# A change to a kernel

A Trainium2 kernel in Tile. Each change is traced through the code before it is run; then its result is given, and at the end why.

## The inputs

From the reference program:

~~~python
D_MODEL = 1024
BATCH = 1
SEQ = 1024
DEPTH = 1
D_MIX = 1024
HG_HEADS = 4
HG_KDIM = 128
HG_VDIM = 128
HG_WIDTH = HG_HEADS * HG_VDIM
HG_CHUNK = 64
SW_HEADS = 4
SW_HDIM = 64
SW_WIDTH = SW_HEADS * SW_HDIM
SW_PATTERNS = ((128, 1), (512, 4), (2048, 16))
SW_BLOCK = 128
RK_HEADS = 4
RK_HDIM = 64
RK_WIDTH = RK_HEADS * RK_HDIM
RK_DECAY_LORA = 64
RK_AAA_LORA = 64
RK_MV_LORA = 32
RK_GATE_LORA = 128
RK_GN_EPS = 64e-5
HG_IN = 4 * HG_WIDTH
SW_IN = 3 * SW_WIDTH
RK_IN = 3 * RK_WIDTH + RK_DECAY_LORA + RK_AAA_LORA + RK_GATE_LORA
N_IN = HG_IN + SW_IN + RK_IN
D_FF = 2816
CONV_W = 3
PLE_DIM = 256
NORM_EPS = 1e-6
kernel_name = 'hymba_style_hgrn2_dilated_rwkv7_hybrid'
~~~

The reference program's inputs, by name, type and shape:

~~~text
x: float32 [1, 1024, 1024]
p: float32 [1, 1, 1024, 256]
w_in: float32 [1, 1024, 3840]
w_out: float32 [1, 1024, 1024]
norm_mix_g: float32 [1, 1024]
norm_ffn_g: float32 [1, 1024]
norm_ple_g: float32 [1, 1024]
final_norm_g: float32 [1024]
hgrn_lower_bounds: float32 [1, 512]
hgrn_gnorm_g: float32 [1, 512]
rwkv_mu: float32 [1, 1024]
rwkv_w0: float32 [1, 256]
rwkv_w2: float32 [1, 64, 256]
rwkv_a0: float32 [1, 256]
rwkv_a2: float32 [1, 64, 256]
rwkv_g2: float32 [1, 128, 256]
rwkv_k_k: float32 [1, 256]
rwkv_k_a: float32 [1, 256]
rwkv_r_k: float32 [1, 4, 64]
rwkv_ln_w: float32 [1, 256]
rwkv_ln_b: float32 [1, 256]
rwkv_v0: float32 [0, 256]
rwkv_v1: float32 [0, 256, 32]
rwkv_v2: float32 [0, 32, 256]
ffn_up: float32 [1, 1024, 5632]
ffn_conv_w: float32 [1, 3, 5632]
ffn_conv_b: float32 [1, 5632]
ffn_down: float32 [1, 2816, 1024]
ple_proj: float32 [1, 256, 1024]
ple_gate: float32 [1, 1024, 1024]
~~~

## The kernel

This version passes the check below. Parts that the changes do not touch are left out, as marked.

~~~python
import math
from contextlib import ExitStack
from itertools import chain
import numpy as np
import concourse.bass as bass
import concourse.tile as tile
from concourse import mybir
F32 = mybir.dt.float32
F32R = mybir.dt.float32r
U8 = mybir.dt.uint8
AF = mybir.ActivationFunctionType
ALU = mybir.AluOpType
AX = mybir.AxisListType
PSUM = bass.MemoryType.PSUM
P = 128
T = 1024
HT = 512
ND = 8
NFF = 22
EPS = 1e-6
GN_EPS = 64e-5
EXP_M05 = math.exp(-0.5)
PC_MIX, PC_FFN, PC_PLE, PC_FIN = 0, 8, 16, 24
PC_LB, PC_GN, PC_MU = 32, 36, 40
PC_W0, PC_A0, PC_KK, PC_KA, PC_RK, PC_LNW, PC_LNB = 48, 50, 52, 54, 56, 58, 60
PC_CW, PC_CB = 62, 62 + 132
PC_LORA = PC_CB + 44
PC_G2 = PC_LORA + 256
NPC = PC_G2 + 256
CC_ID, CC_BONE, CC_MSK, CC_I64 = 0, 128, 256, 384
NC0 = CC_HG = 448
NCC = CC_HG + 12 * 64
def shape_constants():
# ... lines 34 to 37 left out
    same = (pp // 64) == (ff // 64)
# ... lines 39 to 52 left out
    return c, sw
def interleave(order, streams):
    live = dict(streams)
    while live:
        for s in order:
            if s in live and next(live[s], STOP) is STOP:
                del live[s]
def handover(a, b, steps=14):
    for _ in range(steps):
        next(a)
        yield
    for i, _ in enumerate(b):
        if i == 1:
            for _ in a:
                yield
        yield
STOP = object()
class Trunk:
    def __init__(self, tc, a, out, dbg=None, stop=None):
        self.tc, self.nc, self.a, self.out = tc, tc.nc, a, out
        self.dbg = dbg or {}
        self.stop = stop
        self.uid = 0
    def nm(self, s):
        self.uid += 1
        return f"{s}_{self.uid}"
    def load_w(self, src):
        nc = self.nc
        raw = self.wpool.tile([P, 1024], F32, tag="wraw", name=self.nm("wraw"), bufs=2)
        nc.sync.dma_start(raw, src)
        return self.split_w(raw)
    WB = 6
    def split2(self, src, eng):
        nc = self.nc
        hi = self.wpool.tile([P, HT], F32R, tag="whi", name=self.nm("whi"), bufs=self.WB)
        self.cast = nc.scalar.copy(hi, src).ins
        lo = self.wpool.tile([P, HT], F32R, tag="wlo", name=self.nm("wlo"), bufs=self.WB)
        eng.tensor_tensor(lo, src, hi.bitcast(F32), ALU.subtract)
        return hi, lo
    def split_w(self, raw):
        parts = []
        for b in (0, 1):
            self.uid += 1
            parts.append(self.split2(raw[:, b * HT:(b + 1) * HT], self.nc.gpsimd if self.uid % 2 else self.nc.vector))
        def w(k):
            hi, lo = parts[k // 4]
            s = slice((k % 4) * P, (k % 4 + 1) * P)
            return hi[:, s], lo[:, s]
        return w
    def mm3(self, ps, w, x, first, last, halves=(0, 1)):
        nc = self.nc
        (wh, wl), (xh, xl) = w, x
        for hf in halves:
            nc.tensor.matmul(ps[hf], wh, xh[hf], start=first, stop=False)
        for hf in halves:
            nc.tensor.matmul(ps[hf], wh, xl[hf], start=False, stop=False)
        for hf in halves:
            nc.tensor.matmul(ps[hf], wl, xh[hf], start=False, stop=last)
    def dense(self, ps, w, X, ks, halves=(0, 1)):
        ks = list(range(ks)) if isinstance(ks, int) else ks
        for k in ks:
            self.mm3(ps, w(k), X[k], k == ks[0], k == ks[-1], halves)
    def xall(self):
        X = [({}, {}) for _ in range(ND)]
        for h in (1, 0):
            for k in range(ND):
                X[k][0][h] = self.xpool[h].tile([P, HT], F32R, tag=f"xh{k}", name=self.nm("xh"), bufs=1)
                X[k][1][h] = self.xpool[h].tile([P, HT], F32R, tag=f"xl{k}", name=self.nm("xl"), bufs=1)
        return X
    def split_x(self, dst, hf, src, alt=0):
        nc = self.nc
        hi, lo = dst
        nc.scalar.copy(hi[hf], src)
        eng = nc.gpsimd if alt else nc.vector
        eng.tensor_tensor(lo[hf], src, hi[hf].bitcast(F32), ALU.subtract)
    def rstd_bcast(self, acc, scale, eps, mxp):
        nc = self.nc
        ps, pb = mxp if isinstance(mxp, (tuple, list)) else (mxp.tile([P, n], F32, tag="mx", name=self.nm("ps_ss")) for n in (4, HT))
        return self.rstd_spread(self.rstd(ps, (acc,), scale, eps), pb)
    def rstd(self, ps, accs, scale=1.0 / 1024, eps=EPS, wait=False):
        steps = self.rstd_steps(ps, accs, scale, eps)
        return steps if wait else list(steps)[-1]
    def rstd_steps(self, ps, accs, scale, eps):
        nc = self.nc
        for i, acc in enumerate(accs):
# ... lines 138 to 143 left out
            if i == 0:
                r = self.spool.tile([P, n], F32, tag="rst", name=self.nm("rst"), bufs=2)
# ... lines 146 to 148 left out
        r2 = self.spool.tile([P, n], F32, tag="rst2", name=self.nm("rst2"), bufs=2)
        nc.gpsimd.tensor_tensor(r2, r, self.mhalf[:, :n], ALU.pow)
        yield r2
    def rstd_spread(self, r2, pb):
        nc = self.nc
        for tb in range(r2.shape[1]):
            nc.tensor.matmul(pb[:, tb * P:(tb + 1) * P], r2[:, tb:tb + 1].broadcast_to([P, P]), self.ident,
                             start=True, stop=True, is_transpose=True)
        return pb
    def spread2(self, pb, r, n):
        for tb in range(n):
            for h in (0, 1):
                self.nc.tensor.matmul(pb[64 * h:64 * h + 64, tb * P:(tb + 1) * P],
                                      r[:, 2 * tb + h:2 * tb + h + 1].broadcast_to([P, 64]), self.ident,
                                      start=True, stop=True)
    def sq_acc(self, acc, src, first):
        nc = self.nc
        if first:
            nc.scalar.activation(acc, src, AF.Square)
        else:
            t = self.spool.tile([P, HT], F32, tag="sqt", name=self.nm("sqt"), bufs=2)
            nc.scalar.activation(t, src, AF.Square)
            nc.vector.tensor_tensor(acc, acc, t, ALU.add)
    def norm_apply(self, pb, h, g0, hf, X, pool=None):
        nc = self.nc
        for k in range(ND):
            t = (pool or self.spool).tile([P, HT], F32, tag="sqt", name=self.nm("nrm"), bufs=4 if pool else 2)
            nc.vector.scalar_tensor_tensor(t, h(k), self.par[:, g0 + k:g0 + k + 1], pb, ALU.mult, ALU.mult)
            self.split_x(X[k], hf, t, alt=k % 2)
    def build(self):
        tc, nc = self.tc, self.nc
        with ExitStack() as st:
            e = st.enter_context
            self.cpool = e(tc.tile_pool(name="const", bufs=1))
            self.spool = e(tc.tile_pool(name="small", bufs=2))
            self.wpool = e(tc.tile_pool(name="w", bufs=2))
            self.zpool = e(tc.tile_pool(name="z", bufs=1, space=bass.MemoryType.DRAM))
# ... lines 186 to 192 left out
            with tc.tile_pool(name="keep", bufs=1) as keep:
# ... lines 194 to 196 left out
            e(self.pool("edge", side="right")).tile([P, 40], F32, name="edge")
# ... lines 198 to 206 left out
            for n, ks in (("p6", range(4)), ("p5", range(4, ND))):
                self.TX[n] = [[self.xpool[1].tile([P, HT], F32R, tag=f"x{c}{k}", name=f"t{n}{c}{k}", bufs=1) for c in "hl"]
# ... lines 209 to 217 left out
    def pool(self, name, **kw):
        return self.tc.tile_pool(name=name, reuse_waits="tile", **{"bufs": 1, **kw})
    def slot(self, s):
        return self.slots.tile([P, T], F32, tag="slot", name=self.nm(s), bufs=self.NSLOT)
    def setup(self):
        nc = self.nc
        cp = self.cpool
        self.par = cp.tile([P, NPC], F32, name="par")
        self.cst = cp.tile([P, NC0], F32, name="cst")
# ... lines 227 to 229 left out
        self.id64 = self.cst[:, CC_I64:CC_I64 + 64]
        self.cmask = cp.tile([P, NCC - NC0], U8, name="cmask")
        few = cp.tile([P, 8], F32, name="few")
        self.zero, self.ones, self.bone2 = few[:, 0:1], few[:, 1:2], few[:, 2:4]
        nc.vector.memset(few, 0.0)
        nc.vector.memset(self.ones, 1.0)
        nc.vector.memset(self.bone2[0:64, 0:1], 1.0)
        nc.vector.memset(self.bone2[64:128, 1:2], 1.0)
        self.mhalf = cp.tile([P, 16], F32, name="mhalf")
        nc.vector.memset(self.mhalf, -0.5)
        self.omm = cp.tile([P, 8], F32, name="omm")
    def load_params(self):
        nc = self.nc
        nc.sync.dma_start(self.cst, self.a["cst"][:, :NC0])
        nc.gpsimd.dma_start(self.par[:, PC_LORA:], self.a["par"][:, PC_LORA:])
        nc.gpsimd.tensor_scalar(self.omm, self.par[:, PC_MU:PC_MU + 8], -1.0, 1.0, ALU.mult, ALU.add)
    def load_masks(self, tp):
        t = tp.tile([P, NCC - NC0], F32, name="ctmp")
        self.nc.gpsimd.dma_start(t, self.a["cst"][:, NC0:])
        self.nc.gpsimd.tensor_copy(self.cmask, t)
    def hgmask(self, l):
        return self.cmask[:, l * 64:(l + 1) * 64]
    def proj(self, j):
        ps = self.early.pop(j, None)
        if ps is None:
            w = self.load_w(self.a["w_in"][j])
            ps = self.dps.tile([P, T], F32, tag="dp", name=self.nm("dp"))
            self.dense({0: ps[:, :HT], 1: ps[:, HT:]}, w, self.X, ND)
        return ps
    def scale(self, ps, r):
        self.nc.vector.tensor_tensor(ps, ps, r, ALU.mult)
    def phase_mix(self):
        nc, tc = self.nc, self.tc
        self.mix_norm()
        with tc.tile_pool(name="slots", bufs=1) as slots:
            self.slots, self.NSLOT = slots, 8
            self.rwkv()
        self.O, self.done = None, []
        for p in (0, 1):
            self.o_split(6 + p)
        with tc.tile_pool(name="hg", bufs=1) as slots, tc.tile_pool(name="sw", bufs=1) as sp:
            self.slots, self.NSLOT = slots, 11
            self.hgrn_setup()
            self.sp = sp
            self.swmask = sp.tile([P, T], F32, name="swmask")
            nc.scalar.dma_start(self.swmask, self.a["swm"])
            A = handover(self.hgrn_head(0), self.hgrn_head(2))
            B = handover(self.hgrn_head(1), self.hgrn_head(3))
            order = ["C", "A"] + ["M"] * 24
            for r in range(36):
                order += "C" * (r in self.TURNS) + "A" + "B" * (r > 5) + "F" * (r % 2 and r < 16)
            interleave(order, {"A": A, "B": B, "C": self.swa(sp), "F": self.project_late(self.rest), "M": self.more})
    TURNS = [i * 33 // 22 for i in range(1, 23)]
    def mix_norm(self):
        nc = self.nc
        X = self.xall()
        self.X = X
        self.R = self.keep.tile([P, T], F32, name="rstd")
        g = self.par[:, PC_MIX:PC_MIX + ND]
        halves = [slice(hf * HT, (hf + 1) * HT) for hf in (0, 1)]
        self.ps0 = ExitStack()
        ps0 = self.ps0.enter_context(self.pool("ps0", space=PSUM))
        with self.tc.tile_pool(name="st", bufs=1) as sp:
            dummy = sp.tile([P, 1], F32, name="dummy")
            nc.scalar.activation(dummy, self.ones, AF.Square)
            nc.sync.dma_start(self.par[:, :PC_LORA], self.a["par"][:, :PC_LORA])
            xs = [[sp.tile([P, 2, HT], F32, name=f"x{k}_{hf}") for k in range(4)] for hf in (0, 1)]
            xT = self.a["xT"].rearrange("(a two) p t -> a p two t", two=2)
            raws = {}
            for hf, sl in enumerate(halves):
                raws[hf] = self.wpool.tile([P, 1024], F32, tag="wraw", name=self.nm("wraw"), bufs=2)
                nc.sync.dma_start(raws[hf], self.a["w_in"][hf])
                for k in range(4):
                    nc.sync.dma_start(xs[hf][k], xT[k][:, :, sl])
            self.load_params()
            w = {j: self.split_w(raws[j]) for j in (0, 1)}
            self.early = {j: self.dps.tile([P, T], F32, tag="dp", name=self.nm("dp")) for j in (0, 1)}
            self.early[2] = ps0.tile([P, T], F32, name="dp2")
            for hf, sl in enumerate(halves):
                acc = sp.tile([P, HT], F32, tag="sacc", name=self.nm("acc"), bufs=2)
                for k in range(ND):
                    x = xs[hf][k // 2][:, k % 2, :]
                    hi, lo = X[k][0][hf], X[k][1][hf]
                    nc.scalar.activation(hi, x, AF.Copy, scale=g[:, k:k + 1])
                    nc.vector.scalar_tensor_tensor(lo, x, g[:, k:k + 1], hi.bitcast(F32), ALU.mult, ALU.subtract)
                    for j in (0, 1):
                        self.mm3({hf: self.early[j][:, sl]}, w[j](k), X[k], k == 0, k == ND - 1, (hf,))
                    t = sp.tile([P, HT], F32, tag="ssq", name=self.nm("ssq"), bufs=4) if k else acc
                    nc.scalar.activation(t, x, AF.Square)
                    if k:
                        nc.vector.tensor_tensor(acc, acc, t, ALU.add)
                pb = self.rstd_bcast(acc, 1.0 / 1024, EPS, [ps0.tile([P, n], F32, tag="n", name=self.nm("ps_ss"), bufs=2)
                                                            for n in (4, HT)])
                nc.scalar.copy(self.R[:, sl], pb)
                if hf == 0:
                    w[2] = self.load_w(self.a["w_in"][2])
                self.dense({hf: self.early[2][:, sl]}, w[2], X, ND, halves=(hf,))
    def project_rest(self, js):
        nc = self.nc
        w = None
        for i, j in enumerate(js):
            w = w or self.load_w(self.a["w_in"][j])
            ps = self.dps.tile([P, T], F32, tag="dp", name=self.nm("dp"))
            nxt = None
            for k in range(ND):
                self.mm3({0: ps[:, :HT], 1: ps[:, HT:]}, w(k), self.X[k], k == 0, k == ND - 1)
                if k == 3 and i + 1 < len(js):
                    nxt = self.load_w(self.a["w_in"][js[i + 1]])
                if k < ND - 1:
                    yield
            w = nxt
            t = self.keep.tile([P, T], F32, tag="zst", name=self.nm("zst"), bufs=2)
            kind = (j - 8) % 4 if j < 24 else 2
            parts = [(t, ps, self.R)]
            if j < 24 and kind < 3:
                parts = [(t[:, :HT], ps[:, HT:][:, ::-1], self.R[:, HT:][:, ::-1]), (t[:, HT:], ps[:, :HT], self.R[:, :HT])]
            for part in parts:
                self.finish(kind, *part)
            d = self.zpool.tile([P, T], F32, tag=f"z{j}", name=f"z{j}")
            nc.sync.dma_start(d, t)
            self.z[j] = d
            yield
    def finish(self, kind, dst, src, r):
        if kind == 2:
            self.nc.vector.tensor_tensor(dst, src, r, ALU.mult)
        else:
            self.scale(src, r)
            self.nc.scalar.activation(dst, src, AF.Sigmoid)
        if kind in (1, 3):
            self.nc.vector.tensor_tensor(dst, dst, src, ALU.mult)
    def project_late(self, js):
        nc = self.nc
        for j in js:
            w = self.load_w(self.a["w_in"][j])
            t = self.keep.tile([P, T], F32, tag="zst", name=self.nm("zst"), bufs=2)
            d = self.zpool.tile([P, T], F32, tag=f"z{j}", name=f"z{j}")
            kind = (j - 8) % 4 if j < 24 else 2
            turn = j < 24 and kind < 3
            for hf in (0, 1):
                ps = self.mxp.tile([P, HT], F32, tag="mx", name=self.nm("zp"))
                self.dense({hf: ps}, w, self.X, ND, halves=(hf,))
                dst = slice((hf ^ turn) * HT, ((hf ^ turn) + 1) * HT)
                r = self.R[:, hf * HT:(hf + 1) * HT]
                self.finish(kind, t[:, dst], *((ps[:, ::-1], r[:, ::-1]) if turn and hf else (ps, r)))
                nc.sync.dma_start(d[:, dst], t[:, dst])
                if hf:
                    self.z[j] = d
                yield
        self.O = self.xall()
        for k in self.done:
            self.o_split(k)
    def zload(self, j, pool_slot, eng=None):
        t = pool_slot("zl")
        (eng or self.nc.sync).dma_start(t, self.z[j])
        return t
    def mix_in(self, j, ti, name, slot=None):
        nc = self.nc
        ps = self.proj(j)
        self.scale(ps, self.R)
        t = (slot or self.slot)(name)
        nc.scalar.activation(t, ps, AF.Copy, scale=self.omm[:, ti:ti + 1])
        nc.vector.scalar_tensor_tensor(t[:, 1:], ps[:, :T - 1], self.par[:, PC_MU + ti:PC_MU + ti + 1],
                                       t[:, 1:], ALU.mult, ALU.add)
        return t
    def rwkv(self):
        nc, tc = self.nc, self.tc
        lt = self.mix_in(0, 6, "lora")
        nc.scalar.activation(lt[0:64, :], lt[0:64, :], AF.Tanh)
        sg = self.mix_in(1, 7, "sg")
        nc.scalar.activation(sg, sg, AF.Sigmoid)
        self.z = {}
        js = iter((*range(8, 16), 24, 25, 26, 16, 17, 20, 21, 19, 23, 27, 28, 29, 18, 22))
        for p in (0, 1):
            d = {}
            with tc.tile_pool(name=f"pre{p}", bufs=1) as tp:
                self.rwkv_prep(p, tp, lt, d)
                self.rwkv_inverse(p, tp, d)
            lead, n = self.FILL[p]
            fill = self.project_rest([next(js) for _ in range(n)])
            for _ in range(8 * lead):
                next(fill)
            with tc.tile_pool(name=f"rk{p}", bufs=1) as rp:
                self.rwkv_main(p, rp, sg, d, fill)
            self.rwkv_norm(p, sg, d, 1, fill, 6 - 3 * p)
            if p == 0:
                for _ in fill:
                    pass
        self.rest, self.more = list(js), fill
    FILL = (5, 10), (4, 9)
    def rwkv_prep(self, p, tp, lt, d):
        nc, par = self.nc, self.par
        def tr(name):
            return tp.tile([P, T], F32, tag="tr", name=self.nm(name), bufs=8)
        def col(c):
            return par[:, c + p:c + p + 1]
        k = self.mix_in(2 + 3 * p, 2 + p, "k", tr)
        if p == 0:
            self.load_masks(tp)
            self.ps0.close()
            self.mxp = self.psm.enter_context(self.pool("mx", bufs=4, space=PSUM))
        mxp = self.mxp
        sq = tr("kksq")
        nc.scalar.activation(sq, k, AF.Square, scale=col(PC_KK))
        pss = mxp.tile([P, 16], F32, tag="mx", name=self.nm("kks"))
        for tb in range(8):
            nc.tensor.matmul(pss[:, 2 * tb:2 * tb + 2], sq[:, tb * P:(tb + 1) * P], self.bone2, start=True, stop=True)
        r1 = self.spool.tile([P, 16], F32, tag="kr1", name=self.nm("kr1"), bufs=1)
        nc.vector.tensor_scalar(r1, pss, 1e-24, None, ALU.max)
        r2 = self.spool.tile([P, 16], F32, tag="kr2", name=self.nm("kr2"), bufs=1)
        nc.gpsimd.tensor_tensor(r2, r1, self.mhalf, ALU.pow)
        w, a = tr("w"), tr("a")
        for hf in (0, 1):
            sl = slice(hf * HT, (hf + 1) * HT)
            ps = mxp.tile([P, HT], F32, tag="mx", name=self.nm("lo"))
            nc.tensor.matmul(ps, par[0:64, PC_LORA + p * P:PC_LORA + (p + 1) * P], lt[0:64, sl], start=True, stop=True)
            nc.scalar.activation(w[:, sl], ps, AF.Sigmoid, bias=col(PC_W0))
            ps = mxp.tile([P, HT], F32, tag="mx", name=self.nm("lo"))
            nc.tensor.matmul(ps, par[64:128, PC_LORA + p * P:PC_LORA + (p + 1) * P], lt[64:128, sl], start=True, stop=True)
            nc.scalar.activation(a[:, sl], ps, AF.Sigmoid, bias=col(PC_A0))
        nc.scalar.activation(w, w, AF.Exp, scale=-EXP_M05)
        dz = tr("dz")
        w3 = w.rearrange("p (c i) -> p c i", i=64)
        dz3 = dz.rearrange("p (c i) -> p c i", i=64)
        nc.gpsimd.memset(dz, 0.0)
        nc.vector.tensor_copy(dz3[:, :, 0:1], w3[:, :, 0:1])
        nc.vector.memset(w3[:, :, 0:1], 0.0)
        gam = tr("gam")
        nc.vector.tensor_tensor_scan(gam, w, dz, 0.0, ALU.mult, ALU.add)
        ig = tr("ig")
        for hf in (0, 1):
            nc.vector.reciprocal(ig[:, hf * HT:(hf + 1) * HT], gam[:, hf * HT:(hf + 1) * HT])
        ai = tr("ai")
        nc.vector.tensor_tensor(ai, a, ig, ALU.mult)
        r = self.mix_in(3 + 3 * p, 0 + p, "r", tr)
        kkn = tr("kkn")
        for hf in (0, 1):
            sl = slice(hf * HT, (hf + 1) * HT)
            pb = mxp.tile([P, HT], F32, tag="mx", name=self.nm("kkb"))
            self.spread2(pb, r2[:, 8 * hf:8 * hf + 8], 4)
            nc.vector.scalar_tensor_tensor(kkn[:, sl], k[:, sl], col(PC_KK), pb, ALU.mult, ALU.mult)
        ar = self.slots.tile([P, 2, 16, 64], F32, tag="rk_ar", name=self.nm("ar"), bufs=1)
        def c3(t):
            return t.rearrange("p (c i) -> p c i", i=64)
        g3, kk3 = c3(gam), c3(kkn)
        be, kh = self.slot("bhat"), self.slot("khat")
# ... lines 475 to 485 left out
        gC = self.spool.tile([P, 16], F32, tag="gC", name=self.nm("gC"), bufs=1)
# ... lines 487 to 490 left out
        for hf in (0, 1):
            sl = slice(hf * HT, (hf + 1) * HT)
            pb = mxp.tile([P, HT], F32, tag="mx", name=self.nm("bon"))
# ... lines 494 to 496 left out
    QUADS = slice(0, 64), slice(64, 128)
    UNITS = [(u, slice(c, c + 64)) for u in range(4) for c in (0, 64)]
    def rwkv_scores(self, p, tp, d):
        nc, mxp = self.nc, self.mxp
        be3 = d["be"].rearrange("p (c i) -> p c i", i=64)
        sc = self.slot("sc")
        sc3 = sc.rearrange("p (c i) -> p c i", i=64)
        for g in range(4):
            cs = slice(4 * g, 4 * g + 4)
            ps = mxp.tile([P, 4, 64], F32, tag="mx", name=self.nm("sc"))
            for u, q in self.UNITS:
                nc.tensor.matmul(ps[q, u, :], be3[q, 4 * g + u, :], d["ar"][q, 0, 4 * g + u, :], start=True, stop=True)
            nc.vector.tensor_tensor(sc3[:, cs, :], ps, self.msk[:, 0, :].unsqueeze(1).broadcast_to([P, 4, 64]), ALU.mult)
        d["sc"] = sc3
    def rwkv_inverse(self, p, tp, d):
        nc = self.nc
        zs = self.zpool.tile([P, T], F32, tag=f"scz{p}", name=f"scz{p}")
        nc.sync.dma_start(zs, d["sc"].rearrange("p c i -> p (c i)"))
        At = tp.tile([64, 32, 32], F32, tag="tr", name=self.nm("At"), bufs=8)
# ... lines 516 to 520 left out
        Tb = tp.tile([64, 32, 32], F32, tag="tr", name=self.nm("Tb"), bufs=8)
        nc.gpsimd.memset(Tb, 0.0)
        nc.gpsimd.memset(Tb.rearrange("p a b -> p (a b)")[:, 0:1024:33], 1.0)
        tmp = tp.tile([64, 1024], F32, tag="tr", name=self.nm("Tt"), bufs=8)
# ... lines 525 to 530 left out
        Ub = tp.tile([64, 32, 32], F32, tag="tr", name=self.nm("Ub"), bufs=8)
        nc.vector.tensor_copy(Ub, Tb.rearrange("p i c -> p c i"))
        for nm, t, q in (("T", Tb, nc.sync), ("U", Ub, nc.scalar)):
            z = self.zpool.tile([64, T], F32, tag=f"{nm}z{p}", name=f"{nm}z{p}")
            q.dma_start(z, t.rearrange("p i c -> p (i c)"))
            z4 = z.rearrange("(o u) (i c) -> o i u c", o=4, c=32)
            if nm == "T":
                d["T"] = c = self.slots.tile([P, 16, 32], F32, tag="rk_T", name=self.nm("Tc"), bufs=1)
                for o in range(4):
                    q.dma_start(c[32 * o:32 * o + 32], z4[o])
            else:
                d["U"] = c = self.slots.tile([P, 16, 2, 32], F32, tag="rk_U", name=self.nm("Uc"), bufs=1)
# ... lines 543 to 545 left out
    def rwkv_main(self, p, rp, sg, d, fill):
        y = self.slot("y")
        d.update(y=y, y3=y.rearrange("p (c v) -> p c v", v=64), S=None)
        live = [self.rwkv_join(rp, d)]
        for slot in range(22):
            if slot % 4 == 0 and slot < 16:
                live.append(self.rwkv_group(slot // 4, rp, d))
            if slot == 15:
                live.append(self.rwkv_norm_steps(p, sg, d, 0))
            live = [s for s in live if next(s, STOP) is not STOP]
            next(fill, None)
    def rwkv_join(self, rp, d):
        nc, T1, U = self.nc, d["T"], d["U"]
        py = self.mxp.tile([P, 16, 32], F32, tag="mx", name=self.nm("py"))
# ... lines 560 to 562 left out
        Y = rp.tile([P, 16, 32], F32, name=self.nm("Y"))
# ... lines 564 to 566 left out
        pu = self.mxp.tile([P, 16, 32], F32, tag="mx", name=self.nm("pu"))
# ... lines 568 to 574 left out
    HALVES = tuple((slice(a, a + 32), slice(a + 32, a + 64)) for a in (0, 64))
    def rwkv_norm(self, p, sg, d, hf, fill, n):
        for _ in self.rwkv_norm_steps(p, sg, d, hf):
            for _ in range(n):
                next(fill, None)
    def rwkv_norm_steps(self, p, sg, d, hf):
        nc, mxp, par = self.nc, self.mxp, self.par
        y, y3 = d["y"], d["y3"]
        def col(c):
            return par[:, c + p:c + p + 1]
        sl, cs = slice(hf * HT, (hf + 1) * HT), slice(8 * hf, 8 * hf + 8)
        y, y3 = y[:, sl], y3[:, cs, :]
        if hf == 0:
            d["o"] = self.keep.tile([P, T], F32, tag="oc", name=self.nm("oc"), bufs=2)
        o = d["o"][:, sl]
        mean = self.spool.tile([P, 8], F32, tag="kr1", name=self.nm("gnm"), bufs=1)
# ... lines 591 to 594 left out
        var = self.spool.tile([P, 8], F32, tag="kr2", name=self.nm("gnv"), bufs=1)
        nc.vector.tensor_reduce(var, o.rearrange("p (c v) -> p c v", v=64), AX.X, ALU.add)
        nc.vector.tensor_scalar(var, var, 1.0 / 64, GN_EPS, ALU.mult, ALU.add)
        rs = self.spool.tile([P, 8], F32, tag="kr3", name=self.nm("gnr"), bufs=1)
# ... lines 599 to 602 left out
        pt = mxp.tile([P, HT], F32, tag="mx", name=self.nm("yt"))
# ... lines 604 to 608 left out
        pg = mxp.tile([P, HT], F32, tag="mx", name=self.nm("pg"))
# ... lines 610 to 615 left out
    def dump(self, name, t):
        if name in self.dbg:
            self.nc.sync.dma_start(self.dbg[name], t)
    def rwkv_group(self, g, rp, d):
# ... lines 620 to 622 left out
        def c3(t):
            return t.rearrange("p (c i) -> p c i", i=64)[:, cs, :]
        def rt(name, shape, bufs=2):
            return rp.tile(shape, F32, tag=name, name=self.nm(name), bufs=bufs)
        def mx(name, *shape):
            return mxp.tile([P, *shape], F32, tag="mx", name=self.nm(name))
        def wide(t, *dims):
            return t.unsqueeze(1).broadcast_to([P, 4, *dims])
        a, r = ar[:, 0, cs, :], ar[:, 1, cs, :]
        be, kh, v = c3(d["be"]), c3(d["kh"]), c3(d["v"])
        W, KV = rt("W", [P, 2, 4, 128]), rt("KV", [P, 2, 4, 64])
# ... lines 634 to 640 left out
        AR = rt("AR", [P, 4, 2, 64])
# ... lines 642 to 655 left out
        X = rt("X", [P, 4, 128])
# ... lines 657 to 661 left out
        MG = rt("MG", [P, 4, 128])
# ... lines 663 to 667 left out
        N = rt("N", [P, 4, 64])
# ... lines 669 to 676 left out
        before = []
        for u in range(4):
            t = 4 * g + u
            S = d["S"]
# ... lines 681 to 691 left out
        py = mx("pyo", 4, 64)
# ... lines 693 to 703 left out
    def hgrn_setup(self):
# ... lines 705 to 707 left out
        e = sp.tile([P, 4], F32, tag="lbe", name="lbe", bufs=1)
        nc.vector.tensor_tensor(e, lb, lb, ALU.subtract)
        nc.scalar.activation(e, e, AF.Exp)
        s = sp.tile([P, 4], F32, tag="lbs", name="lbs", bufs=1)
        nc.vector.reciprocal(s, e)
        nc.vector.tensor_tensor(s, s, e, ALU.mult)
        self.lb = self.cpool.tile([P, 4], F32, name="lb")
        nc.vector.tensor_tensor(self.lb, s, s, ALU.subtract)
        self.olb = self.cpool.tile([P, 4], F32, name="olb")
        nc.vector.tensor_scalar(self.olb, self.lb, -1.0, 1.0, ALU.mult, ALU.add)
    def hgrn_head(self, h):
        nc, mxp, par, spool = self.nc, self.mxp, self.par, self.spool
        j0 = 8 + 4 * h
        def view(t, off, *dims):
            return bass.AP(t.tensor, t.offset + off, [t.ap[0], *dims])
# ... lines 723 to 732 left out
        S = self.slot("hS")
        nc.gpsimd.memset(S, 0.0)
        S3 = [S[:, a:a + HT].rearrange("p (c i) -> p c i", i=P) for a in (0, HT)]
        def mask(l, q=slice(0, P)):
            return self.hgmask(l)[q].unsqueeze(1).broadcast_to([q.stop - q.start, 4, 64])
        lo, hi = self.QUADS
        D = S3[0][:, :, 0:64]
# ... lines 740 to 742 left out
        own = mxp.tile([P, 2, 4, 64], F32, tag="mx", name=self.nm("hsc"))
# ... lines 744 to 748 left out
        E = S3[0][:, :, 64:128]
        nc.vector.copy_predicated(D, mask(0), own[:, 1])
        nc.vector.copy_predicated(E, mask(0), own[:, 0])
        def blocks(l):
            n = 1 << (l - 1)
            return n, HT // n, ([HT + n, 2], [2 * n, 256 // n], [1, n])
        def keys(l):
            n, nb, half = blocks(l)
            ks = spool.tile([P, HT], F32, tag="sqt", name=self.nm("ks"), bufs=2)
            nc.scalar.copy(view(ks, 0, [n, 2], [2 * n, nb // 2], [1, n]), view(k, 0, *half))
            return ks
        ks = keys(1)
        yield
        for l in range(1, 8):
            n, nb, half = blocks(l)
            qq = view(qt, 0, *half)
            sc = mxp.tile([P, 4, 64], F32, tag="mx", name=self.nm("hsc"))
# ... lines 766 to 793 left out
        V = self.slot("hV")
        for hf in (0, 1):
            pt = mxp.tile([P, HT], F32, tag="mx", name=self.nm("vt"))
# ... lines 797 to 800 left out
        for hf in (0, 1):
            pt = mxp.tile([P, HT], F32, tag="mx", name=self.nm("vt"))
# ... lines 803 to 807 left out
        def at(cc, swap=False):
            c = (4 + cc if cc < 4 else 7 - cc) ^ (4 if swap else 0)
            return slice(c * P, (c + 1) * P)
        for hf in (0, 1):
            pk = mxp.tile([P, 4, P], F32, tag="mx", name=self.nm("hkv"))
# ... lines 813 to 830 left out
        for hf in (0, 1):
            po = mxp.tile([P, 4, P], F32, tag="mx", name=self.nm("hpo"))
# ... lines 833 to 843 left out
        ss = spool.tile([P, 8], F32, tag="hss", name=self.nm("hss"))
        nc.vector.tensor_reduce(ss, sq.rearrange("p (c v) -> p c v", v=P), AX.X, ALU.add)
        nc.vector.tensor_scalar(ss, ss, 1.0 / P, EPS, ALU.mult, ALU.add)
        rs = spool.tile([P, 8], F32, tag="hrs", name=self.nm("hrs"))
# ... lines 848 to 851 left out
        for hf in (0, 1):
            sl = slice((1 - hf) * HT, (2 - hf) * HT)
            pt = mxp.tile([P, HT], F32, tag="mx", name=self.nm("vt"))
# ... lines 855 to 860 left out
    def swa(self, sp):
        pend, fin, load = [], None, self.swa_load(sp, 0)
        yield
        for p in (0, 1):
            d = load
            self.swa_values_in(d)
            for qb in range(10):
                if fin:
                    self.swa_out(*fin)
                    fin = None
                if qb < 8:
                    cur = self.swa_scores(sp, d, qb)
                if qb > 1:
                    fin = self.swa_values(sp, d, *pend.pop(0))
                if 0 < qb < 9:
                    pend[-1:] = [self.swa_turn(sp, *pend[-1])]
                if qb < 8:
                    pend.append((qb, *cur))
                if qb == 7 and p == 0:
                    load = self.swa_load(sp, 1)
                yield
        self.swa_out(*fin)
    def swa_load(self, sp, p):
        d = {"p": p}
        for i, n in enumerate("qkv"):
            d[n] = self.zload(24 + 3 * p + i, lambda n: sp.tile([P, T], F32, tag="sslot", name=self.nm(n), bufs=4),
                              self.nc.gpsimd)
        return d
    def swa_values_in(self, d):
        nc, vc = self.nc, d["v"]
        V = self.sp.tile([P, T], F32, tag="sslot", name=self.nm("sV"), bufs=4)
        for hf in (0, 1):
            pt = self.mxp.tile([P, HT], F32, tag="mx", name=self.nm("vt"))
            for c in range(4):
                nc.tensor.transpose(pt[:, c * P:(c + 1) * P], vc[:, hf * HT + c * P:hf * HT + (c + 1) * P], self.ident)
            nc.scalar.copy(V[:, hf * HT:(hf + 1) * HT], pt)
        d["V"] = V.rearrange("p (b c) -> p b c", c=P)
    HEADS = slice(0, 64), slice(64, 128)
    def swa_scores(self, sp, d, qb):
        nc = self.nc
        qi, nk = qb % 4, (qb + 1) * P
        if qi == 0:
            d["den"] = sp.tile([P, 16], F32, tag="sden", name=self.nm("sden"), bufs=2)
        den = d["den"]
        pq = [self.dps.tile([P, T], F32, tag="dp", name=self.nm("swq")) for _ in self.HEADS]
# ... lines 906 to 910 left out
        for h in (0, 1):
            lg = sp.tile([P, T], F32, tag="lg", name=self.nm("lg"), bufs=4)
# ... lines 913 to 920 left out
    def swa_turn(self, sp, qb, den, lgs):
        nc, nk, pT = self.nc, (qb + 1) * P, []
        for lg in lgs:
            t = sp.tile([P, T], F32, tag="pT", name=self.nm("pT"), bufs=2)
            pT.append(t)
            for b in range(0, nk, HT):
                w = min(HT, nk - b)
                pt = self.mxp.tile([P, HT], F32, tag="mx", name=self.nm("swt"))
                for kb in range(w // P):
                    nc.tensor.transpose(pt[:, kb * P:(kb + 1) * P], lg[:, b + kb * P:b + (kb + 1) * P], self.ident)
                (nc.vector.tensor_copy if b else nc.scalar.copy)(t[:, b:b + w], pt[:, :w])
        return qb, den, pT
    def swa_values(self, sp, d, qb, den, pT):
        nc = self.nc
        if qb == 0:
            d["o"] = self.keep.tile([P, T], F32, tag="zst", name=self.nm("ob"), bufs=2)
        o = d["o"]
        po = self.mxp.tile([P, P], F32, tag="mx", name=self.nm("swo"))
# ... lines 939 to 945 left out
    def swa_out(self, d, qb, o, den):
        nc, k = self.nc, 4 + d["p"]
        pd = self.mxp.tile([P, HT], F32, tag="mx", name=self.nm("swd"))
        self.spread2(pd, den, 4)
        os = slice((qb - 3) * P, (qb + 1) * P)
        nc.vector.tensor_tensor(o[:, os], o[:, os], pd, ALU.mult)
        if qb == 7:
            self.o[k] = o
            self.dump(f"o{k}", o)
            self.o_split(k)
    def o_split(self, k):
        if self.O is None:
            self.done.append(k)
            return
        for hf in (0, 1):
            self.split_x(self.O[k], hf, self.o[k][:, hf * HT:(hf + 1) * HT], alt=hf)
    def phase_out(self, hp, x0, emb):
        nc = self.nc
        self.h = [hp.tile([P, T], F32, name=f"h{k}") for k in range(ND)]
        self.hd = [[self.zpool.tile([P, HT], F32, tag=f"hd{k}_{hf}", name=f"hd{k}_{hf}") for hf in (0, 1)] for k in range(ND)]
        for k in range(ND):
            nc.scalar.dma_start(self.h[k], self.a["xT"][k])
        acc = hp.tile([P, HT], F32, name="acc")
        turns = [(0, (0, 1)), (1, (0, 1)), *((m, (0,)) for m in range(2, ND)), *((m, (1,)) for m in range(2, ND))]
        ws = [self.load_w(self.a["w_out"][m]) for m, _ in turns[:2]]
        def rows(m, halves):
            ps = self.dps.tile([P, T], F32, tag="dp", name=self.nm("dp"))
            self.dense([ps[:, :HT], ps[:, HT:]], ws.pop(0), self.O, (6, 7, 0, 1, 4, 2, 3, 5), halves)
            turns.pop(0)
            order = ExitStack()
            if len(turns) > 1:
                ws.append(self.load_w(self.a["w_out"][turns[1][0]]))
                order.enter_context(self.tc.issue_after(self.cast))
            with order:
                for g in halves:
                    u = self.h[m][:, g * HT:(g + 1) * HT]
# ... lines 982 to 992 left out
        self.ped = [self.zpool.tile([P, T], F32, tag=f"pe{m}", name=f"pe{m}") for m in range(ND)]
# ... lines 994 to 1007 left out
        for m in range(5):
            self.embed(m, pw, px, self.dps.tile([P, T], F32, tag="dp", name=self.nm("dp")))
        self.pe_in = (pw, px)
        return pb
    def embed(self, m, pw, px, ps):
        s = slice(m * P, (m + 1) * P)
        for k in (0, 1):
            (wh, wl), (xh, xl) = pw[k], px[k]
            self.mm3({0: ps[:, :HT], 1: ps[:, HT:]}, (wh[:, s], wl[:, s]),
                     ({0: xh[:, :HT], 1: xh[:, HT:]}, {0: xl[:, :HT], 1: xl[:, HT:]}), k == 0, k == 1)
        t = self.wpool.tile([P, T], F32, tag="wraw", name=self.nm("pst"), bufs=2)
        self.nc.scalar.copy(t, ps)
        self.nc.scalar.dma_start(self.ped[m], t)
    def tile16(self, i, dt):
        return self.t16.tile([P, HT], dt, tag=f"t{i}", name=self.nm(f"t{i}"), bufs=1)
    def pe_load(self, raws, dst, pool, src, k):
        raw = raws.tile([P, T], F32, tag="praw", name=self.nm("praw"), bufs=2)
        self.nc.sync.dma_start(raw, self.a[src][k])
        hi, lo = (pool.tile([P, T], F32R, name=self.nm(n)) for n in ("peh", "pel"))
        for c in (slice(0, HT), slice(HT, T)):
            self.nc.scalar.copy(hi[:, c], raw[:, c])
            self.nc.vector.tensor_tensor(lo[:, c], raw[:, c], hi[:, c].bitcast(F32), ALU.subtract)
        dst.append((hi, lo))
    def mul(self, *jobs):
        nc = self.nc
        for k in range(4):
            s = slice(k * P, (k + 1) * P)
            for part in range(3):
                for ps, w, X, start in jobs:
                    nc.tensor.matmul(ps, w[part == 2][:, s], X[k][part == 1], start=start and k == part == 0,
                                     stop=k == 3 and part == 2, skip_group_check=not start)
    def banks(self, tag):
        return self.fps.tile([P, T], F32, tag=tag, name=self.nm("b" + tag), bufs=2)
    def load_up(self, j):
        t = self.ep.tile([P, T], F32, tag="raw", name=self.nm("raw"), bufs=4)
        self.nc.sync.dma_start(t, self.a["ffn_up"][j])
        return t
    def op_tiles(self, pool, *names):
        for n in names:
            self.TX[n] = [[pool.tile([P, HT], F32R, name=f"t{n}{p}{k}") for p in "hl"] for k in range(4)]
    def op_split(self, n, k, src):
        hi, lo = self.TX[n][k]
        self.nc.scalar.copy(hi, src)
        self.nc.vector.tensor_tensor(lo, src, hi.bitcast(F32), ALU.subtract)
    def ffn_norm(self, hf, pb):
        def steps():
            for k in (0, 1, 2, 3, 4, 5, 6, 7) if hf == 0 else (0, 4, 1, 5, 2, 6, 3, 7):
                t = self.h[k][:, hf * HT:(hf + 1) * HT]
                self.nc.vector.scalar_tensor_tensor(t, t, self.par[:, PC_FFN + k:PC_FFN + k + 1], pb, ALU.mult, ALU.mult)
                if hf == 0:
                    self.op_split("p2" if k >= 4 else "p1", k % 4, t)
                yield
        return steps() if hf == 0 else list(steps())
    def ffn_first(self):
        self.units = [{"f": f} for f in range(NFF)]
        for d in self.units[:2]:
            d["raw"], d["rav"] = self.load_up(d["f"]), self.load_up(NFF + d["f"])
        for d in self.units[:2]:
            d["w1"] = self.split2(d["raw"][:, :HT], self.nc.vector)
    def ffn_operands(self, hs, up, emb):
        nc, h = self.nc, self.h
        V, G = nc.vector, nc.gpsimd
# ... lines 1070 to 1075 left out
        def t4(k):
            V.scalar_tensor_tensor(B21[k], us[k], -1.0, B21[k], ALU.mult, ALU.subtract)
        for k in range(4):
            V.tensor_tensor(B11[k], B11[k], B12[k], ALU.subtract)
            us[k] = self.spool.tile([P, HT], F32, tag="sqt", name=self.nm("nu"), bufs=2)
# ... lines 1081 to 1102 left out
        for n, B in (("p7", B12), ("p3", B22), ("p4", B21)):
# ... lines 1104 to 1107 left out
    def keep_first(self, d):
        d["e"] = self.ep.tile([P, HT], F32, tag="e", name=self.nm("e"), bufs=2)
        self.nc.scalar.copy(d["e"], d["G"][:, :HT])
    def phase_up(self):
        nc, par, ep, cv, TX = self.nc, self.par, self.ep, self.cv, self.TX
        V, G = nc.vector, nc.gpsimd
        NK = NFF // 2
        self.gz = {n: [self.zpool.tile([P, HT], F32, tag=f"g{n}{k}", name=f"g{n}{k}") for k in range(NK)]
                   for n in ("b11", "b21", "b22", "t7", "u", "t4", "t5")}
        ncw = self.cpool.tile([P, 3 * NFF], F32, name="ncw")
# ... lines 1118 to 1120 left out
        def sums(d):
            a11, a12 = d["raw"][:, :HT], d["raw"][:, HT:]
            a21, a22 = d["rav"][:, :HT], d["rav"][:, HT:]
            s7 = ep.tile([P, HT], F32, tag="s7", name=self.nm("s7"), bufs=1)
            V.tensor_tensor(s7, a11, a21, ALU.add)
            s6 = ep.tile([P, HT], F32, tag="s6", name=self.nm("s6"), bufs=2)
            V.tensor_tensor(s6, s7, a22, ALU.add)
            V.tensor_tensor(a21, a21, a22, ALU.add)
            d["s"] = {"3": s6, "4": a22, "5": a21, "6": s6, "7": s7, "2": a12}
        def w(d, n):
            if n == "3":
                V.tensor_tensor(d["s"]["3"], d["s"]["3"], d["s"]["2"], ALU.add)
            return self.split2(d["s"][n], V if n in "7" else G)
        def unit(d, prev):
# ... lines 1135 to 1168 left out
            d["v"] = cv.tile([P, HT], F32, tag="v", name=self.nm("v"), bufs=2)
# ... lines 1170 to 1178 left out
            x = cv.tile([P, HT], F32, tag="x", name=self.nm("x"), bufs=1)
# ... lines 1180 to 1182 left out
        def conv(d, part):
# ... lines 1184 to 1186 left out
            t = cv.tile([P, T], F32, tag="cg" if part == 0 else "ct", name=self.nm("ct"), bufs=2 - part)
# ... lines 1188 to 1195 left out
        def gate(d):
# ... lines 1197 to 1207 left out
            t5, u, t4 = (cv.tile([P, HT], F32, tag=n, name=self.nm(n)) for n in ("t5", "u", "t4"))
# ... lines 1209 to 1227 left out
    def phase_down(self, ple):
        nc = self.nc
        V, G = nc.vector, nc.gpsimd
        NK = NFF // 2
# ... lines 1232 to 1234 left out
        h0 = [hp[0].tile([P, HT], F32, name=f"h2_{k}_0") for k in range(4)]
        h1 = self.h1 = [hp[0].tile([P, 2, HT], F32, name=f"h2_{k}_1") for k in range(2)]
        wst = self.wst = ple.enter_context(self.pool("ws", side="right"))
        xs = [self.tile16(i, F32) for i in range(6)]
        S = {k: self.tile16(6 + k, F32) for k in (0, 1)}
# ... lines 1240 to 1242 left out
        for k in range(2, NK):
            S[k] = xl.tile([P, HT], F32, name=f"sr{k}")
        hp.append(ple.enter_context(self.pool("h3")))
        h0 += [hp[1].tile([P, HT], F32, name=f"h2_{k}_0") for k in range(4, ND)]
        h1 += [hp[1].tile([P, 2, HT], F32, name=f"h2_{k}_1") for k in range(2, 4)]
        h = [[h0[k], h1[k // 2][:, k % 2, :]] for k in range(ND)]
        W1 = [wa.tile([P, HT], F32, name=f"wa{k}") for k in range(NK)]
        W2 = [wa.tile([P, HT], F32, name=f"wb{k}") for k in range(NK)]
        def block(k, r, c):
            return wd[2 * k + c - 1][:, (r - 1) * HT:r * HT]
        def op_p1(k):
            nc.sync.dma_start(S[k], block(k, 1, 1))
            return S[k]
        def op_p7(k):
            nc.sync.dma_start(W1[k], block(k, 2, 1))
            V.tensor_tensor(S[k], S[k], W1[k], ALU.add)
            return S[k]
        def op_p6(k):
            nc.sync.dma_start(W2[k], block(k, 2, 2))
            V.tensor_tensor(S[k], S[k], W2[k], ALU.add)
            return S[k]
        def op_p5(k):
            V.tensor_tensor(W1[k], W1[k], W2[k], ALU.add)
            return W1[k]
        def op_p4(k):
            return W2[k]
        def op_p2(k):
            t = wst.tile([P, HT], F32, tag="ws", name=self.nm("ws"), bufs=4)
            nc.sync.dma_start(t, block(k, 1, 2))
            V.tensor_tensor(S[k], S[k], t, ALU.add)
            return t
        def op_p3(k):
            return S[k]
        self.ix = 0
        def run(op, z, hook={}):
            bs = [self.banks(n) for n in "gv"]
            ps = [b[:, c:c + HT] for b in bs for c in (0, HT)]
            for k in range(NK):
                for _ in range(2):
                    if k and todo:
                        todo.pop(0)()
                if k in hook:
# ... lines 1285 to 1292 left out
                for part in range(3):
                    for m in range(4):
                        nc.tensor.matmul(ps[m], wt[part == 2][:, m * P:(m + 1) * P], (xh, xl)[part == 1],
                                         start=k == part == 0, stop=k == NK - 1 and part == 2)
            return ps
        todo = []
        def into(ps, *where):
            def one(t, m, op):
                return lambda: V.tensor_tensor(t, t, ps[m], op)
            todo.extend(one(h[4 * (r - 1) + m][c - 1], m, op) for m in range(4) for r, c, op in where)
        def reload(i):
            def go():
                for k in (2 * i, 2 * i + 1):
                    for hf in (0, 1):
                        nc.sync.dma_start(h[k][hf], self.hd[k][hf])
            return go
        ADD, SUB = ALU.add, ALU.subtract
# ... lines 1310 to 1320 left out
        for hf in (0, 1):
            for k in range(ND):
                for i in (0, 1):
                    self.X[k][i][hf] = xp[hf].tile([P, HT], F32R, name=self.nm("xh"))
# ... lines 1325 to 1327 left out
    def ple_norm(self, hf):
        acc = self.wst.tile([P, HT], F32, tag="ws", name=self.nm("acc"), bufs=4)
        for i, m in enumerate((4, 5, 6, 7, 0, 1, 2, 3)):
            self.sq_acc(acc, self.h[m][hf], i == 0)
        yield
        b = self.banks("g")
        r = self.rstd(b[:, 0:4], (acc,))
        yield
        self.norm_apply(self.rstd_spread(r, b[:, HT:]), lambda k: self.h[k][hf], PC_PLE, hf, self.X)
    def phase_ple(self, ple):
        nc = self.nc
        V = nc.vector
        pp = ple.enter_context(self.pool("ple"))
        shared = 3
        Q = 256
        def first_half(acc):
            b = self.banks("g")
            r = self.rstd(b[:, 0:4], (acc,))
            yield
            pb = self.rstd_spread(r, b[:, HT:])
            for m in range(ND):
                t = pp.tile([P, HT], F32, tag="ot", name=self.nm("ot"), bufs=3)
                V.scalar_tensor_tensor(t, self.h[m][0], self.par[:, PC_FIN + m:PC_FIN + m + 1], pb, ALU.mult, ALU.mult)
                (nc.sync if m % 2 else nc.scalar).dma_start(self.out[m][:, :HT], t)
        def quarter(c, accs):
# ... lines 1353 to 1360 left out
            pc = self.spool.tile([P, Q], F32, tag="sqt", name=self.nm("pc"), bufs=2)
            nc.scalar.copy(pc, self.rstd_spread(r, pair[:, HT:HT + Q]) if c else pb)
            for m in (4, 5, 0, 6, 7, 1, 3, 2):
# ... lines 1364 to 1370 left out
                if m in (5, 7, 1, 2):
                    k = m // 2
                    o = self.out[2 * k:2 * k + 2].rearrange("m p t -> p m t")
                    (nc.scalar if c and k % 2 else nc.sync).dma_start(o[:, :, HT + c * Q:HT + (c + 1) * Q], self.h1[k][:, :, q])
        def gate(m, hf, ps, t, pe, q=slice(0, HT)):
            hm = self.h[m][hf]
            nc.scalar.activation(t[:, q], ps, AF.Sigmoid)
            V.tensor_tensor(t[:, q], t[:, q], pe[:, q], ALU.mult)
            V.tensor_tensor(hm[:, q], hm[:, q], t[:, q], ALU.add)
        side = self.ple_norm(1)
        for hf in (0, 1):
            sl = slice(hf * HT, (hf + 1) * HT)
            acc = pp.tile([P, HT], F32, tag="acc", name=self.nm("acc")) if hf == 0 else \
                self.wst.tile([P, HT], F32, tag="ws", name=self.nm("acc"), bufs=4)
            for m in range(ND):
                w = self.load_w(self.a["ple_gate"][m])
                pe = pp.tile([P, HT], F32, tag="pe", name=self.nm("pe"), bufs=3)
# ... lines 1388 to 1390 left out
                t = pp.tile([P, HT], F32, tag="gt", name=self.nm("gt"), bufs=2)
                if hf and m == ND - 1:
                    break
                self.dense({hf: ps}, w, self.X, ND, halves=(hf,))
                gate(m, hf, ps, t, pe)
                self.sq_acc(acc, self.h[m][hf], m == 0)
                if hf and m < shared:
                    hm = self.h[m][hf]
                    nc.scalar.activation(hm, hm, AF.Copy, scale=self.par[:, PC_FIN + m:PC_FIN + m + 1])
# ... lines 1400 to 1403 left out
        sq = self.spool.tile([P, HT], F32, tag="sqt", name=self.nm("sqt"), bufs=2)
        def part(c, ks):
            q = slice(c * Q, (c + 1) * Q)
            for k in ks:
                self.mm3({1: pair[:, c * HT:c * HT + Q]}, w(k), [{1: x[1][:, q]} for x in self.X[k]], k == 0, k == ND - 1, (1,))
        def rest(c):
            q = slice(c * Q, (c + 1) * Q)
            gate(ND - 1, 1, pair[:, c * HT:c * HT + Q], t, pe, q)
            return nc.scalar.activation(sq[:, q], self.h[ND - 1][1][:, q], AF.Square).ins
# ... lines 1413 to 1427 left out
HG, SW, RK = 0, 2048, 2816
def in_blocks():
    b = [RK + 768, RK + 896]
    for p in (0, 1):
        b += [RK + 256 + p * P, RK + p * P, RK + 512 + p * P]
    for h in range(4):
        b += [HG + 512 + h * P, HG + h * P, HG + 1024 + h * P, HG + 1536 + h * P]
    for p in (0, 1):
        b += [SW + p * P, SW + 256 + p * P, SW + 512 + p * P]
    return b
def col_blocks(w, starts):
    kt = w.shape[0] // P
    w4 = w.reshape(kt, P, w.shape[1])
    return np.ascontiguousarray(np.stack(
        [w4[:, :, s:s + P].transpose(1, 0, 2).reshape(P, kt * P) for s in starts]))
def lay_out(inp):
    f = {k: np.asarray(v) for k, v in inp.items()}
    def cols(v):
        return v.reshape(-1, P).T
# ... lines 1447 to 1467 left out
def kernel(**inputs):
# ... lines 1469 to 1472 left out
    for name, v in lay_out(inputs).items():
        arrays[f"in_{name}_dram"] = v
        args[name] = nc.dram_tensor(f"in_{name}_dram", v.shape, mybir.dt.from_np(v.dtype), kind="ExternalInput").ap()
    out = nc.dram_tensor("out_0_dram", (ND, P, T), F32, kind="ExternalOutput").ap()
# ... lines 1477 to 1482 left out
~~~

## The check

Each version is built for the chip and then run in the instruction-level simulator with its race detector on. The run must end, and the outputs must be finite and agree with the reference within bounds. A version can fail by a data race, a semaphore race, a deadlock, NaN or inf, wrong values, a read of memory that it has not written, or a refusal by the build. The simulator fills memory that was never written with NaN and refuses most reads of bytes that still belong to an earlier tile. Tile gives a tile its slot at its first write; tiles of one tag take their slots in the order in which the code first writes them, while other ready work may be reordered; a deadlock over slots is found when the kernel is built.

## Change 1, to the kernel above

~~~diff
--- before.py
+++ after.py
@@ -277,8 +277,9 @@
             B = handover(self.hgrn_head(1), self.hgrn_head(3))
             order = ["C", "A"] + ["M"] * 24
             for r in range(36):
-                order += "C" * (r in self.TURNS) + "A" + "B" * (r > 5) + "F" * (r % 2 and r < 16)
+                order += "C" * (r in self.TURNS) + "A" + "B" * (r > 5) + "F" * (r in self.LATE)
             interleave(order, {"A": A, "B": B, "C": self.swa(sp), "F": self.project_late(self.rest), "M": self.more})
+    LATE = (0, 2, 4, 6, 9, 12, 15, 18, 21, 24, 26, 28)
     TURNS = [i * 33 // 22 for i in range(1, 23)]
     def mix_norm(self):
         nc = self.nc
@@ -398,7 +399,7 @@
         sg = self.mix_in(1, 7, "sg")
         nc.scalar.activation(sg, sg, AF.Sigmoid)
         self.z = {}
-        js = iter((*range(8, 16), 24, 25, 26, 16, 17, 20, 21, 19, 23, 27, 28, 29, 18, 22))
+        js = iter((*range(8, 16), 24, 25, 26, 16, 17, 20, 21, 27, 28, 29, 18, 22, 19, 23))
         for p in (0, 1):
             d = {}
             with tc.tile_pool(name=f"pre{p}", bufs=1) as tp:
@@ -415,7 +416,7 @@
                 for _ in fill:
                     pass
         self.rest, self.more = list(js), fill
-    FILL = (5, 10), (4, 9)
+    FILL = (5, 8), (4, 8)
     def rwkv_prep(self, p, tp, lt, d):
         nc, par = self.nc, self.par
         def tr(name):
~~~

### Trace

1. Hunks.
- Hunk 1: "F" turns come from `LATE` (rounds 0 to 28). This moves `project_late` in trace order; tags `zst` (bufs=2), `mx`, `wraw`, `whi`/`wlo`, `xh`/`xl`.
- Hunk 2: `js` reordered; 19 and 23 go last.
- Hunk 3: `FILL` counts 8 and 8 instead of 10 and 9.

2. Split of the 22 blocks.
- Before: p=0 fill 8..15, 24, 25; p=1 fill 26, 16, 17, 20, 21, 19, 23, 27, 28; `rest` = 29, 18, 22. That is 6 yields, a 7th step for `self.O = self.xall()`, and 8 F turns at r=1..15.
- After: p=0 fill 8..15; p=1 fill 24, 25, 26, 16, 17, 20, 21, 27; `rest` = 28, 29, 18, 22, 19, 23.

3. Does `next(fill)` without a default raise? A block gives 7+1 = 8 yields. p=0 needs 40 of 64, p=1 needs 32 of 64, so neither raises. For p=1, `rwkv_main` adds 22 (54) and `rwkv_norm` 3 per step; 24 M turns cover the last 10 at most. Blocks 24..26 are done in the lead, before `swa_load(sp, 0)`.

4. F steps: r0 28/hf0, r2 28/hf1, r4 29/hf0, r6 29/hf1, r9 and r12 block 18, r15 and r18 block 22, r21 and r24 block 19, r26 and r28 block 23. The 12 turns use up the 12 yields. The 13th step, `self.O = self.xall()`, needs another pass: `while live` repeats `order`, and F comes up in r0 of pass two.

5. C steps. `TURNS` = i*33//22 = 1, 3, 4, 6, 7, 9, 10, 12, 13, 15, 16, 18, 19, ... The leading C runs `swa_load(sp, 0)`. Then p=0: qb0 r1, qb1 r3, qb2 r4, qb3 r6, qb4 r7, qb5 r9, qb6 r10, qb7 r12, qb8 r13, qb9 r15. Then p=1: qb0 r16, qb1 r18, qb2 r19, qb9 at i=20 (r30), the last `swa_out` at i=21 (r31).
`swa_load(sp, 1)` at r12 reads `self.z[27]`, `[28]`, `[29]`, set by M, r2 and r6. These reads have their writers.

6. Tag `zst` has three users: `project_rest`, `project_late` (`t = self.keep.tile([P, T], F32, tag="zst", ..., bufs=2)`) and `swa_values` (`d["o"] = self.keep.tile(..., tag="zst", name=self.nm("ob"), bufs=2)` when the popped qb is 0, at loop qb2). New order: t28 (r0), ob0 (r4, C precedes F), t29 (r4), t18 (r9), t22 (r15), ob1 (r19), t19 (r21), t23 (r26).

7. When is ob0 released? Its `swa_out` with qb == 7 runs at r16 and calls `self.o_split(k)`, k=4. With `if self.O is None: self.done.append(k)`, the read is deferred to `for k in self.done: self.o_split(k)`.
- Before: the 7th F turn at r13 set `self.O`, so ob0 was split at r16, before ob1 at r19. At most ob0 plus one `t` were live.
- After: `self.O` is None through all of pass one, so the last readers of ob0 come after block 23.

8. Live count from r19. ob0 holds one slot until `split_x` into `self.O[4]`. ob1 holds the other; it is read at r31 and its split is deferred as well (k=5). t19 needs a third slot, first written after ob0 and ob1 in tag order.

9. Can the scheduler run the deferred splits early and free a slot? `split_x` writes `O[k]` tiles with tags `xh{k}`/`xl{k}`, `bufs=1`, the same tags as `self.X`. O[4] gets its slot only when X[4] is released, after every `self.dense({hf: ps}, w, self.X, ND, ...)`, block 23 included.
- Block 19 needs two `mx` tiles and block 23 two more; the pool has `bufs=4`. None is released until `finish` writes t19 or t23.
- In principle the four matmul groups could hold all four slots, but `hgrn_head` and `swa` tiles of tag `mx` are first written between r21 and r28 (`swt` in `swa_turn` at r21 onward, `swo`, `swd`). These must share the remaining slots while the block-19 tiles stay held. Taken one at a time they rotate through the remaining slots, so a free-pool allocator could reach 23/hf1 if the hgrn tiles in between do not depend on z19.
- j=19 is j0+3 of head 2, presumably loaded in lines that are left out. Its position is not visible. In-order slot rotation would block at once.

10. Left out: `self.z[18]`, `[22]`, `[19]`, `[23]` are read in the hidden part of `hgrn_head`, and now appear at r12, r18, r24, r28. A read too early would raise a KeyError in the build; this cannot be checked. The deferred `o_split` of hgrn outputs also keeps `slot` tiles (NSLOT 11) live longer.

11. Weighing. The printed lines show three live `zst` tiles against two slots from r21. Release of ob0 and ob1 depends on X's release, which depends on blocks 19 and 23 finishing matmuls whose PSUM cannot be evacuated without t19. The one escape needs all four `mx` slots held while engine queues run far out of trace order. A slot deadlock found at build is forecast first; a trace-time lookup error ranks second.

Verdict before the run: it deadlocks (chance of passing: 12 in 100).

### Result

The version deadlocked.

~~~text
DeadlockException: Deadlock detected!
Tile xh_968_5848 (needed by I-5870, InstTensorCopy from kernel.py::125) is waiting for a slot of tag 'xh6' of pool 'x1' (bufs=1); all of that tag's slots are held by xh_13_101.
Tile xh_970_5850 (needed by I-5874, InstTensorCopy from kernel.py::125) is waiting for a slot of tag 'xh7' of pool 'x1' (bufs=1); all of that tag's slots are held by xh_15_103.
Tile xh_956_5836 (needed by I-5878, InstTensorCopy from kernel.py::125) is waiting for a slot of tag 'xh0' of pool 'x1' (bufs=1); all of that tag's slots are held by xh_1_89.
Tile xh_964_5844 (needed by I-5882, InstTensorCopy from kernel.py::125) is waiting for a slot of tag 'xh4' of pool 'x1' (bufs=1); all of that tag's slots are held by xh_9_97.
Tile xh_958_5838 (needed by I-5886, InstTensorCopy from kernel.py::125) is waiting for a slot of tag 'xh1' of pool 'x1' (bufs=1); all of that tag's slots are held by xh_3_91.
Tile zst_834_5125 (needed by I-5153, InstActivation from kernel.py::358) is waiting for a slot of tag 'zst' of pool 'keep' (bufs=2); all of that tag's slots are held by ob_599_3988, ob_796_4995.
Tile whi_1005_6023 (needed by I-6024, InstTensorCopy from kernel.py::88) is waiting for a slot of tag 'whi' of pool 'w' (bufs=6); all of that tag's slots are held by whi_1000_5968, whi_902_5499, whi_905_5503, whi_990_5954, whi_993_5958, whi_997_5964.
Tile wraw_1020_6127 (needed by I-6128, InstDMACopy from kernel.py::82) is waiting for a slot of tag 'wraw' of pool 'w' (bufs=2); all of that tag's slots are held by wraw_1003_6021, wraw_1011_6085.
Tile ks_932_5669 (needed by I-5670, InstTensorCopy from kernel.py::759) is waiting for a slot of tag 'sqt' of pool 'small' (bufs=2); all of that tag's slots are held by ks_899_5494, ks_923_5612.
If the tiles on a line above must be live at the same time, raise bufs= for their tag or give some of them another tag.
  line 1478, in kernel: with tile.TileContext(nc) as tc:
~~~

## Trying a fix

Steps 6 to 8 found this fault: the `zst` line's two holders, `ob_599` and `ob_796`, are ob0 and ob1, and the waiting `zst_834` is t19 (`bufs=2`). `LATE` set it off; all 12 block turns plus a 13th for `self.O` must precede ob1 at r19.

~~~diff
--- before.py
+++ after.py
@@ -280,5 +280,5 @@
                 order += "C" * (r in self.TURNS) + "A" + "B" * (r > 5) + "F" * (r in self.LATE)
             interleave(order, {"A": A, "B": B, "C": self.swa(sp), "F": self.project_late(self.rest), "M": self.more})
-    LATE = (0, 2, 4, 6, 9, 12, 15, 18, 21, 24, 26, 28)
+    LATE = (0, 1, 2, 4, 5, 6, 8, 9, 10, 12, 13, 14, 16)
     TURNS = [i * 33 // 22 for i in range(1, 23)]
     def mix_norm(self):
~~~

Blocks 28, 29, 18, 22, 19 and 23 end at r14, and the 13th turn at r16 sets `self.O`, so ob0's split waits on no tile behind ob1. After ob0 only one `zst` slot rotates, as before the change. No tag grows, and each `z` entry comes no later than in the failing version. The remaining risk is a hidden tie over `mx` or `slot` tiles, since `self.O` comes three rounds later than originally; it weighs little. Chance of passing: 84 in 100.

The patched version passed the check.

The run confirms the cure for the check; the patched version was not run on a chip. `js`, `FILL` and six late blocks stay, but their turns end in round 14 instead of 28, so the later spread is given up. "all 12 block turns plus a 13th for `self.O` must precede ob1" is too strict: a tile keeps its slot from its first write, so by the count of `zst` slots no turn after the 11th, block 23/hf0, has to come before ob1.

## Why change 1 failed

The rule comes from the code and the check: a slot is taken at the first write, in code order within a tag, and kept until the last reader. A tile whose last reader waits for the end of a stream must not fill the last slot which that stream still needs.

The kernel before change 1 has the same deferred `o_split`, but with three late blocks it first wrote the last `t` in round 9 and set `self.O` in round 13, both before ob1 in round 19.

On a chip. The build stops while the instructions are being ordered, so no program exists and nothing reaches a chip.

The trace in hindsight. Steps 6 to 8 decided it. Step 9 supplied the link through the `xh` tags. Its escape, all four matmul groups finishing without t19, did not occur: `self.X` tiles still held their slots. Step 9 rested on left-out lines for where block 19 is loaded, step 10 for the `self.z` lookups. The result settles step 10's lookups: tracing ended without a KeyError. Its worry about `slot` tiles did not show in the message, and the patched version passed with `self.O` set in round 16.

To carry over. When a change moves the turns of an interleaved stream later or gives that stream more tiles to write, list the first write and last reader of every tile on each shared tag and count the live tiles against `bufs`. Include readers deferred until that stream ends, such as `o_split` waiting for `self.O`.
